# A change to a kernel

A Trainium2 kernel in Tile. Each change is traced through the code before it is run; then its result is given, and at the end why.

## The inputs

From the reference program:

~~~python
D_MODEL = 2048
BATCH = 1
SEQ = 256
DEPTH = 1
GRID_W = 64
D_ATTN = D_MODEL // 2
HEAD_DIM = 128
N_ATTN_HEADS = D_ATTN // HEAD_DIM
WIN_R = 8
WIN_C = 16
D_REC = D_MODEL - D_ATTN
REC_BLOCKS = 8
REC_BLOCK_W = D_REC // REC_BLOCKS
CONV_W = 4
C_RG = 8.0
D_IN_PROJ = 3 * D_ATTN + 2 * D_REC
D_FF = -(-8 * D_MODEL // (3 * 256)) * 256
D_PLE = 256
EPS = 1e-6
NEG_INF = -1e9
GLA_HEADS = 4
GLA_DK = 64
GLA_DV = 128
GLA_GATE_RANK = 16
GLA_TAU = 16.0
GLA_CHUNK = 64
DIL_HEADS = 12
DIL_PATTERNS = ((128, 1), (512, 4), (2048, 16))
ROPE_THETA = 500000.0
ROPE_DIM = HEAD_DIM // 4
MASK_VALUE = -1e30
PEER_HEADS = 8
PEER_NKEYS = 128
PEER_NEXPERTS = PEER_NKEYS * PEER_NKEYS
PEER_QDIM = 256
PEER_TOPK = 16
PEER_TOKEN_BLOCK = 128
GLA_QK_W = GLA_HEADS * GLA_DK
GLA_V_W = GLA_HEADS * GLA_DV
DIL_W = DIL_HEADS * HEAD_DIM
MIX_W = GLA_V_W + DIL_W
IN_SPLITS = (GLA_QK_W, GLA_QK_W, GLA_V_W, GLA_GATE_RANK, GLA_GATE_RANK, GLA_V_W, DIL_W, DIL_W, DIL_W)
IN_W = sum(IN_SPLITS)
def setup_inputs(seed=0):
    out = dict(first_inputs(seed))
    for name, value in second_inputs(seed + 1).items():
        if name != "x":
            out[name + "_2"] = value
    return out
def setup_inputs(seed=0):
    import zlib
    import numpy as np
    out = dict(_drawn_inputs(seed))
    spreads = {}
    factors = {'rpb': 4.123,
     'b_rg_a': 8.0,
     'b_rg_i': 8.0,
     'g_attn_out': 3.862,
     'g_rec_out': 3.746,
     'g_mix_post': 2.938,
     'g_ffn_pre': 3.043,
     'g_ffn_post': 3.99,
     'g_ple_pre': 7.586,
     'g_ple_post': 4.067,
     'norm1_g_2': 5.567,
     'gla_up_f_2': 3.262,
     'gla_bias_f_2': 6.991,
     'gla_up_b_2': 3.577,
     'gla_bias_b_2': 7.076,
     'gla_out_g_2': 25.692,
     'q_norm_g_2': 8.0,
     'k_norm_g_2': 8.0,
     'norm2_g_2': 33.68}
    for name, (base, spread) in spreads.items():
        noise = np.random.default_rng([zlib.crc32(name.encode()), seed]).standard_normal(out[name].shape)
        drawn = base * np.exp(spread * noise) if base else spread * noise
        out[name] = jnp.asarray(drawn.astype(out[name].dtype))
    for name, factor in factors.items():
        out[name] = (out[name] * factor).astype(out[name].dtype)
    return out
~~~

## The kernel

This version passes the check below. Parts that the changes do not touch are left out, as marked.

~~~python
from collections import deque
from contextlib import ExitStack
import concourse.bass as bass
import concourse.tile as tile
from concourse import mybir
from concourse._compat import with_exitstack
F32 = mybir.dt.float32
F32R = mybir.dt.float32r
BF16 = mybir.dt.bfloat16
U32 = mybir.dt.uint32
I32 = mybir.dt.int32
AF = mybir.ActivationFunctionType
ALU = mybir.AluOpType
AX = mybir.AxisListType
PSUM = bass.MemoryType.PSUM
DRAM = bass.MemoryType.DRAM
P = 128
S = 256
D = 2048
NK = D // P
EPS = 1e-6
DFF = 5632
NF = DFF // 512
BIG = 3.0e38
HSCALE = 128.0 ** -0.5
AHEAD = 20
NSLOT = 28
NEV = 7
LOOK = 3
MANUAL = ()
TCKW = {}
WIDE = 2
SKEW = 3
SC0 = 1.7
PB = 1.6
RES = 12
NFILL = 2
GP = 3
DP = 3
V_CW, V_CB, V_BA, V_BI, V_LAM = 0, 32, 40, 56, 72
V_GREC, V_GATT = 88, 96
V_GPRE, V_GFFN, V_GPLE, V_N1, V_N2 = 104, 120, 136, 152, 168
NV = 184
class Prog:
    def __init__(self):
        self.items = []
        self._pre = None
    def pre(self, fn):
        self._pre = fn
    def w(self, src, fn, cols=1024, pool_lo=False):
        self.items.append(("w", src, fn, cols, pool_lo, self._pre))
        self._pre = None
    def wm(self, srcs, fn):
        self.items.append(("wm", srcs, fn))
    def do(self, fn):
        self.items.append(("do", fn))
    def budget(self, b):
        self.items.append(("budget", b))
    def side(self, fn, alone=True):
        self.items.append(("side", fn, alone))
    def join(self):
        self.items.append(("join",))
@with_exitstack
def block_kernel(ctx, tc, a, out, stop=None):
    nc = tc.nc
    te, ve, sc, gp = nc.tensor, nc.vector, nc.scalar, nc.gpsimd
    const = ctx.enter_context(tc.tile_pool(name="const", bufs=1))
    wp = ctx.enter_context(tc.tile_pool(name="wp", bufs=4))
    act = ctx.enter_context(tc.tile_pool(name="act", bufs=NSLOT))
    ev = ctx.enter_context(tc.tile_pool(name="ev", bufs=NEV))
    sm = ctx.enter_context(tc.tile_pool(name="sm", bufs=2))
    ps = ctx.enter_context(tc.tile_pool(name="ps", bufs=4, space=PSUM))
    dr = ctx.enter_context(tc.tile_pool(name="dr", bufs=1, space=DRAM))
    cnt = [0]
    def nm(s):
        cnt[0] += 1
        return f"{s}_{cnt[0]}"
    def slot(shape, s, dt=F32):
        return act.tile(shape, dt, tag="s4", name=nm(s))
    def e2(shape, s, dt=F32):
        return ev.tile(shape, dt, tag="e2", name=nm(s))
    def small(shape, s, dt=F32, bufs=None):
        return sm.tile(shape, dt, tag=s, name=nm(s), bufs=bufs or 2)
    def junk():
        return ev.tile([P, 512], BF16, tag="junk", name=nm("junk"), bufs=2)
    def p_mm(s="mm"):
        return ps.tile([P, 512], F32, tag="mm", name=nm(s), bufs=4)
    def p_tp(shape, s="tp"):
        return ps.tile(shape, F32, tag="tp", name=nm(s), bufs=2)
    def p_at(shape, s="at"):
        return ps.tile(shape, F32, tag="at", name=nm(s), bufs=2)
    def f(ap):
        return ap.bitcast(F32)
    ident = const.tile([P, P], F32, name="ident")
    vec = const.tile([P, NV], F32, name="vec")
    iota = const.tile([P, P], F32, name="iota")
    ones2 = const.tile([P, 2], F32, name="ones2")
    mhalf = const.tile([P, 8], F32, name="mhalf")
    h = [const.tile([P, D], F32, name=f"h{m}") for m in range(2)]
    def hc(m, j):
        return h[m][:, j * 512:(j + 1) * 512]
    def rstd(ssq, n, width, name, r=None):
        t = small([P, n], name + "t")
        ve.tensor_reduce(t, ssq, axis=AX.X, op=ALU.add)
        t2 = small([P, n], name + "u")
        ve.tensor_scalar(t2, t, 1.0 / width, EPS, op0=ALU.mult, op1=ALU.add)
        r = small([P, n], name) if r is None else r
        gp.tensor_tensor(r, t2, mhalf[:, :n], op=ALU.pow)
        return r
    def rsqrt(r, x, n):
        g = small([P, n], "rsg", I32, bufs=4)
        y = small([P, n], "rsy", bufs=4)
        ve.tensor_single_scalar(g, x.bitcast(I32), 1, op=ALU.logical_shift_right)
        ve.tensor_scalar(r.bitcast(I32), g, -1.0, 1597463007.0, op0=ALU.mult, op1=ALU.add)
        for _ in range(3):
            ve.tensor_tensor(y, r, r, op=ALU.mult)
            ve.tensor_tensor(y, y, x, op=ALU.mult)
            ve.tensor_scalar(y, y, -0.5, 1.5, op0=ALU.mult, op1=ALU.add)
            ve.tensor_tensor(r, r, y, op=ALU.mult)
    def hilo(hi, lo, src, g=None):
        if g is None:
            sc.activation(hi, src, AF.Copy)
            ve.tensor_tensor(lo, src, f(hi), op=ALU.subtract)
        else:
            sc.activation(hi, src, AF.Copy, scale=g)
            ve.scalar_tensor_tensor(lo, src, g, f(hi), op0=ALU.mult, op1=ALU.subtract)
    def mm3(pt, xh, xl, wh, wl, first, last):
        te.matmul(pt, xh, wh, start=first, stop=False)
        te.matmul(pt, xh, wl, start=False, stop=False)
        te.matmul(pt, xl, wh, start=False, stop=last)
    prog = Prog()
    def gemm(blocks, kps, kall, src, xt, evac, pool_lo=False, state=None, ncol=512):
        state = {} if state is None else state
        for kp in kps:
            for b in blocks:
                def fn(wh, wl, kp=kp, b=b):
                    if kp == kall[0]:
                        state[b] = [p_mm(), p_mm()]
                    for jj in range(2):
                        for m in range(2):
                            xh, xl = xt(2 * kp + jj, m)
                            c = slice(jj * ncol, (jj + 1) * ncol)
                            mm3(state[b][m][:, :ncol], xh, xl, wh[:, c], wl[:, c],
                                kp == kall[0] and jj == 0, kp == kall[1] and jj == 1)
                prog.w(src(b, kp), fn, pool_lo=pool_lo)
                if kp == kall[1] and evac is not None:
                    prog.do(lambda b=b: evac(b, state[b]))
        return state
    emit = {}
    def units_m(b, kps, kall, xt, state, units, m):
        for kp, (wh, wl) in zip(kps, units):
            for jj in range(2):
                xh, xl = xt(2 * kp + jj, m)
                c = slice(jj * 512, (jj + 1) * 512)
                mm3(state[b][m], xh, xl, wh[:, c], wl[:, c],
                    kp == kall[0] and jj == 0, kp == kall[1] and jj == 1)
    def gemm_tail(b, kps, kall, src, xt, evac_m, bound=None):
        kps = list(kps)
        state = gemm([b], kps[:-SKEW], kall, src, xt, None)
        kps = kps[-SKEW:]
        def fn(units):
            for m in range(2):
                units_m(b, kps, kall, xt, state, units, m)
                if m == 1 and bound is not None:
                    bound.update(0, [0])
                evac_m(b, m, state[b][m])
                if bound is not None:
                    bound.rstd(m)
            if bound is not None:
                emit["fetch"](1)
                bound.update(0, [1])
                emit["fetch"](2)
                bound.update(0, [2, 3])
        prog.wm([src(b, kp) for kp in kps], fn)
    def gemm_head(b, kps, kall, src, xt, evac, bound, then=None):
        kps = list(kps)
        state = {}
        def fn(units):
            state[b] = [p_mm(), p_mm()]
            units_m(b, kps[:SKEW], kall, xt, state, units, 0)
            bound.update(1, range(4))
            while fillers:
                fillers.pop(0)()
            units_m(b, kps[:SKEW], kall, xt, state, units, 1)
            bound.stats()
        prog.wm([src(b, kp) for kp in kps[:SKEW]], fn)
        if then is not None:
            then()
        return gemm([b], kps[SKEW:], kall, src, xt, evac, state=state)
    fillers = []
    class Bound:
        def __init__(self, name, parts, nxt, xt, gcol, late=None):
            self.name, self.parts, self.nxt, self.xt, self.gcol = name, parts, nxt, xt, gcol
            self.late, self.r = late, {}
        def rstd(self, m):
            self.r[m] = rstd(st["post" + self.name][:, m:m + 1], 1, D, "p%d" % m + self.name)
        def update(self, m, js):
            for j in js:
                if j == 1 and self.late is not None:
                    self.late(m)
                ve.scalar_tensor_tensor(hc(m, j), self.parts[j][:, m], self.r[m], hc(m, j),
                                        op0=ALU.mult, op1=ALU.add)
                norm_T_m(self.xt, j, self.gcol, m)
        def stats(self):
            for m in range(2):
                stats(self.nxt, ms=[m])
                first_r(self.nxt, m)
    def both(evac_m):
        def e(b, pts):
            for m in range(2):
                evac_m(b, m, pts[m])
        return e
    class XT:
        def __init__(self, n):
            self.h, self.l, self.n = {}, {}, n
        def alloc(self, j):
            self.h[j] = slot([P, 4, S], "xh", F32R)
            self.l[j] = slot([P, 4, S], "xl", F32R)
            return self.h[j], self.l[j]
        def __call__(self, kt, m):
            j, i = divmod(kt, 4)
            c = slice(m * P, (m + 1) * P)
            return self.h[j][:, i, c], self.l[j][:, i, c]
    def norm_T(xt, j, gcol):
        xh, xl = xt.alloc(j)
        for q in range(2):
            pt = p_tp([P, 2, S])
            for i in range(2):
                kt = 4 * j + 2 * q + i
                for m in range(2):
                    te.transpose(pt[:, i, m * P:(m + 1) * P], h[m][:, kt * P:(kt + 1) * P], ident)
            for i in range(2):
                kt = 4 * j + 2 * q + i
                hilo(xh[:, 2 * q + i], xl[:, 2 * q + i], pt[:, i], vec[:, gcol + kt:gcol + kt + 1])
    def norm_T_m(xt, j, gcol, m):
        if m == 0:
            xt.alloc(j)
        xh, xl = xt.h[j], xt.l[j]
        c = slice(m * P, (m + 1) * P)
        pt = p_tp([P, 4, P])
        for i in range(4):
            te.transpose(pt[:, i], h[m][:, (4 * j + i) * P:(4 * j + i + 1) * P], ident)
        for i in range(4):
            kt = 4 * j + i
            hilo(xh[:, i, c], xl[:, i, c], pt[:, i], vec[:, gcol + kt:gcol + kt + 1])
    def block_T(xt, j, tok):
        xh, xl = xt.alloc(j)
        for q in range(2):
            pt = p_tp([P, 2, S])
            for i in range(2):
                for m in range(2):
                    te.transpose(pt[:, i, m * P:(m + 1) * P],
                                 tok[m][:, (2 * q + i) * P:(2 * q + i + 1) * P], ident)
            hilo(xh[:, 2 * q:2 * q + 2], xl[:, 2 * q:2 * q + 2], pt)
    def evac_scaled(dst, pts, r):
        sc.activation(dst[:, 0], pts[0], AF.Copy, scale=r[:, 0:1])
        return ve.tensor_scalar(dst[:, 1], pts[1], r[:, 1:2], None, op0=ALU.mult)
    def to_channels(tok, cols=4):
        pts = []
        for q in range(cols // 2):
            pt = p_tp([P, 2, S])
            for i in range(2):
                for m in range(2):
                    te.transpose(pt[:, i, m * P:(m + 1) * P],
                                 tok[:, m, (2 * q + i) * P:(2 * q + i + 1) * P], ident)
            pts.append(pt)
        return pts
    st = {}
    xt1 = XT(NK)
    def load0():
        nc.scalar.dma_start(vec, a["vec"])
        ve.memset(ones2, 1.0)
        ve.memset(mhalf, -0.5)
    def load_x():
        with tc.issue_after(st["dma"].ins):
            nc.sync.dma_start(ident, a["ident"])
            nc.sync.dma_start(iota, a["iota"])
            for m in range(2):
                nc.sync.dma_start(h[m], a["x"][m])
    def prep0(kp):
        j, o = divmod(2 * kp, 4)
        if o == 0:
            st["xT", j] = slot([P, 4, S], "xT0")
            xt1.alloc(j)
        t = st["xT", j]
        nc.sync.dma_start(t[:, o:o + 2], a["xT"][:, j, o:o + 2])
        for i in (o, o + 1):
            kt = 4 * j + i
            hilo(xt1.h[j][:, i], xt1.l[j][:, i], t[:, i], vec[:, V_GPRE + kt:V_GPRE + kt + 1])
    def stats(name, js=range(4), ms=range(2)):
        if name not in st:
            st[name] = small([P, 2, 4], "ss" + name, bufs=1)
        for j in js:
            for m in ms:
                sc.activation(junk(), hc(m, j), AF.Square, accum_out=st[name][:, m, j:j + 1])
    def first_r(name, m=None):
        if "r" + name not in st:
            st["r" + name] = small([P, 2], "r" + name, bufs=1)
        for m in (range(2) if m is None else [m]):
            rstd(st[name][:, m:m + 1], 1, D, "q" + name, st["r" + name][:, m:m + 1])
    load0()
    def make_s8():
        lam = vec[:, V_LAM:V_LAM + 16]
        ab, e, w, w2, po, t = (small([P, 16], "lam%d" % i, bufs=1) for i in range(6))
        ve.tensor_scalar(t, lam, -1.0, None, op0=ALU.mult)
        ve.tensor_tensor(ab, lam, t, op=ALU.min)
        sc.activation(e, ab, AF.Exp)
        ve.tensor_scalar(w, e, 2.0, None, op0=ALU.add)
        ve.reciprocal(w2, w)
        ve.tensor_tensor(w, e, w2, op=ALU.mult)
        ve.tensor_tensor(w2, w, w, op=ALU.mult)
        ve.memset(po, 1.0 / 19.0)
        for k in (17, 15, 13, 11, 9, 7, 5, 3, 1):
            ve.tensor_tensor(po, po, w2, op=ALU.mult)
            ve.tensor_scalar(po, po, 1.0 / k, None, op0=ALU.add)
        ve.scalar_tensor_tensor(po, po, 2.0, w, op0=ALU.mult, op1=ALU.mult)
        s8 = const.tile([P, 16], F32, name="s8")
        n8 = const.tile([P, 16], F32, name="n8")
        ve.scalar_tensor_tensor(s8, t, 0.0, po, op0=ALU.max, op1=ALU.add)
        ve.tensor_scalar(s8, s8, 8.0, None, op0=ALU.mult)
# ... lines 321 to 323 left out
    def rec_gen(g):
        xr, yg = st["xr", g], st["yg", g]
        if g == 0:
            with tc.issue_after(st["xr_evac"].ins):
                make_s8()
            yield 2.0
        xc = slot([P, 4, S], "xc")
        for q, pt in enumerate(to_channels(xr)):
            for i in range(2):
                n = 4 * g + 2 * q + i
                y = xc[:, 2 * q + i]
                x = pt[:, i]
                def cw(j, n=n):
                    return vec[:, V_CW + j * 8 + n:V_CW + j * 8 + n + 1]
# ... lines 338 to 345 left out
        for z in range(2):
# ... lines 347 to 350 left out
            for i in range(4):
                n = 4 * g + i
                pt = p_at([P, 2, S])
                te.matmul(pt[:, 0], wa[:, i, 0], xc[:, i], start=True, stop=True)
                te.matmul(pt[:, 1], wa[:, i, 1], xc[:, i], start=True, stop=True)
                zc = z * 8 + n
                sc.activation(rg[z][:, i], pt[:, 0], AF.Sigmoid, bias=vec[:, V_BA + zc:V_BA + zc + 1])
                sc.activation(ig[z][:, i], pt[:, 1], AF.Sigmoid, bias=vec[:, V_BI + zc:V_BI + zc + 1])
                yield 0.9
            gp.tensor_tensor(ig[z], ig[z], xc, op=ALU.mult)
        for z in range(2):
            av[z] = slot([P, 4, S], "av")
# ... lines 363 to 374 left out
        for z in range(2):
# ... lines 376 to 378 left out
            for i in range(4):
# ... lines 380 to 383 left out
                yield 0.6
            hs.append(hz)
        gy = slot([P, 4, S], "gy")
        for q, pt in enumerate(to_channels(yg)):
            sc.activation(gy[:, 2 * q:2 * q + 2], pt, AF.Gelu_apprx_tanh)
            yield 0.6
        gp.tensor_tensor(hs[0], hs[0], hs[1], op=ALU.add)
        ve.tensor_tensor(gy, gy, hs[0], op=ALU.mult)
        yield 1.1
# ... lines 393 to 403 left out
    def channel_sums(sqT):
        gp.tensor_tensor(sqT[:, 0:2], sqT[:, 0:2], sqT[:, 2:4], op=ALU.add)
        gp.tensor_tensor(sqT[:, 0], sqT[:, 0], sqT[:, 1], op=ALU.add)
    def token_sums(sqT, name, g):
        if name not in st:
            st[name] = small([P, 2, 2], name, bufs=1)
        pt = p_at([P, 2, 2])
        for m in range(2):
            te.matmul(pt[:, m], sqT[:, 0, m * P:(m + 1) * P], ones2, start=True, stop=True)
        ve.tensor_copy(st[name][:, :, g:g + 1], pt[:, :, 0:1])
    def softmax_rows(E, negm, s_sb, den):
        for m in range(2):
            sc.activation(E[:, m], s_sb[:, m], AF.Exp, bias=negm[:, m:m + 1], accum_out=den[:, m:m + 1])
    def scale_rows(E, den):
        rd = small([P, 2], "rden", bufs=4)
        ve.reciprocal(rd, den)
        for m in range(2):
            ve.tensor_scalar(E[:, m], E[:, m], rd[:, m:m + 1], None, op0=ALU.mult)
    def probs_T(E):
        pt = p_tp([P, 2, S])
        for kb in range(2):
            for m in range(2):
                te.transpose(pt[:, kb, m * P:(m + 1) * P], E[:, m, kb * P:(kb + 1) * P], ident)
        PT = e2([P, 2, S], "PT")
        sc.activation(PT, pt, AF.Copy)
        return PT
    def attend(v, i, PT):
        pt = p_at([P, S])
        for kb in range(2):
            te.matmul(pt, v[:, kb, i * P:(i + 1) * P], PT[:, kb], start=kb == 0, stop=kb == 1)
        return pt
    def attn1_gen(g):
# ... lines 436 to 438 left out
        for dst, srcb in ((qT, q), (kT, k)):
            for qq, pt in enumerate(to_channels(srcb)):
                if qq:
                    sc.activation(dst[:, 2:4], pt, AF.Copy)
                else:
                    ve.tensor_copy(dst[:, 0:2], pt)
                yield 0.6
# ... lines 446 to 448 left out
        def scores(i):
            if i % 2 == 0:
                bias[i // 2] = slot([P, 2, 2, S], "bias")
                nc.scalar.dma_start(bias[i // 2], a["bias"][2 * g + i // 2])
            pt = p_at([P, 2, S])
            for m in range(2):
                te.matmul(pt[:, m], qT[:, i, m * P:(m + 1) * P], kT[:, i], start=True, stop=True)
            s_sb = e2([P, 2, S], "s_sb")
            mx = small([P, 2], "mx", bufs=4)
            for m in range(2):
# ... lines 459 to 466 left out
        def values(i):
            pt = attend(v, i, PT.pop(i))
            n = 4 * g + i
            hilo(xh[:, i], xl[:, i], pt, vec[:, V_GATT + n:V_GATT + n + 1])
            sc.activation(sqT[:, i], pt, AF.Square)
        yield None
        for i in range(6):
# ... lines 474 to 476 left out
            if 1 <= i <= 4:
                PT[i - 1] = probs_T(pr.pop(i - 1))
                yield 0.3
            if i < 4:
                scores(i)
                yield 1.6
            yield None
        channel_sums(sqT)
        yield None
        yield None
        token_sums(sqT, "ssatt", g)
        yield 0.2
    def evac_in1(key):
        def ev1(b, pts):
            t = slot([P, 2, 512], key[0])
            r = st["rn0"]
            if key[0] == "q":
                if "rq" not in st:
                    st["rq"] = small([P, 2], "rq", bufs=1)
                    ve.tensor_scalar(st["rq"], r, HSCALE, None, op0=ALU.mult)
                r = st["rq"]
            st[key[0] + "_evac"] = evac_scaled(t, pts, r)
            st[key] = t
        return ev1
    order = [("yg", 0), ("xr", 0), ("yg", 1), ("xr", 1)]
    for g in range(2):
        order += [("q", g), ("k", g), ("v", g)]
    for b, key in enumerate(order):
        if b == 0:
            s0 = {}
            for kp in range(8):
                prog.pre(lambda kp=kp: prep0(kp))
                if kp == 6:
                    prog.do(load_x)
                if kp == 7:
                    prog.do(lambda: (stats("n0"), first_r("n0")))
                gemm([b], [kp], (0, 7), lambda b, kp: a["w_in"][b, kp], xt1, evac_in1(key), state=s0)
        else:
            gemm([b], range(8), (0, 7), lambda b, kp: a["w_in"][b, kp], xt1, evac_in1(key))
        if key[0] == "xr":
            prog.side(lambda g=key[1]: rec_gen(g))
        if key[0] == "v":
            prog.side(lambda g=key[1]: attn1_gen(g))
    prog.budget(1.4)
    gb = {}
    def load_gb(name):
        t = [slot([P, 2, 512], "gb") for _ in range(2)]
        for i in range(2):
            nc.scalar.dma_start(t[i], a["gb_" + name][i])
        gb[name] = t
    mix = {}
    prog.do(lambda: load_gb("mix"))
    def evac_rec(b, pts):
        if "rrec" not in st:
            st["rrec"] = rstd(st["ssrec"], 2, 1024, "rrec")
        mix[b] = slot([P, 2, 512], "mix")
        evac_scaled(mix[b], pts, st["rrec"])
    def post_sq(name, b, m, t):
        key = "post" + name
        if key not in st:
            st[key] = small([P, 2, 4], key, bufs=1)
        sc.activation(junk(), t, AF.Square, accum_out=st[key][:, m, b:b + 1])
    def times_g(name, b, dst, src, eng=None):
        (eng or ve).tensor_tensor(dst, src, gb[name][b // 2][:, b % 2], op=ALU.mult)
    def evac_att(b, m, pt):
        if "ratt" not in st:
            st["ratt"] = rstd(st["ssatt"], 2, 1024, "ratt")
        t = mix[b][:, m]
        ve.scalar_tensor_tensor(t, pt, st["ratt"][:, m:m + 1], t, op0=ALU.mult, op1=ALU.add)
        post_sq("mix", b, m, t)
        if b < 3:
            times_g("mix", b, t, t)
    gemm_w = lambda name: (lambda b, kp: a[name][b, kp])
    for b in range(4):
        if b == 0:
            prog.do(lambda: None)
        gemm([b], range(0, 4), (0, 3), gemm_w("w_out"), xtm, evac_rec)
    prog.join()
    xtf = XT(NK)
    pT = XT(2)
    ple = {}
    pdram = dr.tile([4, P, 2, 512], F32, name="pdram")
    def load_p():
        t = slot([P, 2, S], "pT")
        nc.scalar.dma_start(t, a["pT"])
        pT.h[0] = slot([P, 2, S], "ph", F32R)
        pT.l[0] = slot([P, 2, S], "pl", F32R)
        hilo(pT.h[0], pT.l[0], t)
    def proj(blocks, away=False):
        for n, b in enumerate(blocks):
            def fn(wh, wl, b=b, n=n):
                pts = [p_mm(), p_mm()] if n % 2 else [p_at([P, 512]), p_at([P, 512])]
                for jj in range(2):
                    for m in range(2):
                        xh, xl = pT(jj, m)
                        c = slice(jj * 512, (jj + 1) * 512)
                        mm3(pts[m], xh, xl, wh[:, c], wl[:, c], jj == 0, jj == 1)
                def evac():
                    t = slot([P, 2, 512], "ple")
                    for m in range(2):
                        sc.activation(t[:, m], pts[m], AF.Copy)
                    if away:
                        nc.scalar.dma_start(pdram[b], t)
                    else:
                        ple[b] = t
                fillers.append(evac)
            prog.w(a["w_proj"][b, 0], fn)
    def load_ple():
        for b in range(NFILL):
            ple[b] = slot([P, 2, 512], "ple")
            nc.scalar.dma_start(ple[b], pdram[b])
    prog.do(load_p)
    bound1 = Bound("mix", mix, "n1", xtf, V_GFFN, lambda m: times_g("mix", 3, mix[3][:, m], mix[3][:, m], gp))
    for b in range(3):
        gemm([b], range(4, 8), (4, 7), gemm_w("w_out"), xtm, both(evac_att))
    gemm_tail(3, range(4, 8), (4, 7), gemm_w("w_out"), xtm, evac_att, bound1)
    proj(range(0, NFILL), True)
    ffT = XT(44)
    gatep, tokp = {}, {}
    for b in range(NF):
        if b == 0:
            gate = gemm_head(b, range(8), (0, 7), gemm_w("w_gate"), xtf, None, bound1)
        else:
            gate = gemm([b], range(1), (0, 7), gemm_w("w_gate"), xtf, None)
            prog.do(lambda b=b: block_T(ffT, b - 1, tokp.pop(b - 1)))
            gemm([b], range(1, 8), (0, 7), gemm_w("w_gate"), xtf, None, state=gate)
        def evac_gate(b=b, gate=gate):
            gatep[b] = []
            for m in range(2):
                t = e2([P, 512], "silu")
                sc.activation(t, gate[b][m], AF.Silu, scale=st["rn1"][:, m:m + 1])
                gatep[b].append(t)
        prog.do(evac_gate)
        def evac_up(b, pts):
            tok = []
            for m in range(2):
                t = gatep[b][m]
                ve.scalar_tensor_tensor(t, pts[m], st["rn1"][:, m:m + 1], t, op0=ALU.mult, op1=ALU.mult)
                tok.append(t)
            tokp[b] = tok
        gemm([b], range(8), (0, 7), gemm_w("w_up"), xtf, evac_up)
    ffo = {}
    prog.do(lambda: load_gb("ffn"))
    xtp = XT(NK)
    def evac_down(b, m, pt):
        if m == 0:
            ffo[b] = slot([P, 2, 512], "ffo")
        post_sq("ffn", b, m, pt)
        if b < 3:
            times_g("ffn", b, ffo[b][:, m], pt)
        else:
            down_last[m] = pt
    down_last = {}
    bound2 = Bound("ffn", ffo, "n2", xtp, V_GPLE,
                   lambda m: times_g("ffn", 3, ffo[3][:, m], down_last[m]))
    for b in range(3):
        down = gemm([b], range(1), (0, 21), gemm_w("w_down"), ffT, None)
        if b == 0:
            prog.do(lambda: block_T(ffT, NF - 1, tokp.pop(NF - 1)))
# ... lines 636 to 642 left out
    def evac_pgate(b, m, pt):
        t = e2([P, 512], "sig")
        sc.activation(t, pt, AF.Sigmoid, scale=st["rn2"][:, m:m + 1])
        t2 = ple[b][:, m]
        ve.tensor_tensor(t2, t2, t, op=ALU.mult)
        post_sq("ple", b, m, t2)
        if b < 3:
            times_g("ple", b, t2, t2)
# ... lines 651 to 656 left out
    def load_gla():
        st["gc"] = slot([P, 7, P], "gc")
        nc.scalar.dma_start(st["gc"], a["gla_c"])
        st["updiag"] = slot([P, 2, 512], "updiag")
        nc.scalar.dma_start(st["updiag"], a["updiag"])
        st["outg"] = slot([P, 512], "outg")
        nc.scalar.dma_start(st["outg"], a["outg"])
    prog.do(load_gla)
    gdp = {}
    def gd_unit(u):
        def fn(wh, wl):
            if u == 0:
                gdp["p"] = p_mm()
            for i in range(8):
                kt = 8 * u + i
                j, k = divmod(kt, 4)
                xh, xl = xt2.h[j][:, k], xt2.l[j][:, k]
                c = slice(i * P, (i + 1) * P)
                pt = gdp["p"][:, :S]
                te.matmul(pt, wh[:, c], xh, start=kt == 0, stop=False)
                te.matmul(pt, wl[:, c], xh, start=False, stop=False)
                te.matmul(pt, wh[:, c], xl, start=False, stop=kt == 15)
        return fn
    def evac_gd():
        st["gdT"] = e2([P, S], "gdT")
        ve.tensor_copy(st["gdT"], gdp["p"][:, :S])
    def evac_in2(key):
        def e(b, pts):
            t = slot([P, 2, 512], key[0])
            if key[0] == "ra":
                for m in range(2):
                    sc.activation(t[:, m], pts[m], AF.Silu, scale=st["rn3"][:, m:m + 1])
                    gp.tensor_tensor(t[:, m], t[:, m], st["outg"], op=ALU.mult)
            else:
                evac_scaled(t, pts, st["rn3"])
            st[key] = t
        return e
# ... lines 694 to 713 left out
        for _ in range(GP):
# ... lines 715 to 736 left out
    def gla_qk_gen():
        qk = st["qk", 0]
        st["inc"] = {}
        for m in range(2):
# ... lines 741 to 768 left out
            M = slot([P, 4, P], "M")
# ... lines 770 to 848 left out
    def load_dil():
        st["qkg"] = slot([P, 2, P], "qkg")
        nc.scalar.dma_start(st["qkg"], a["qkg"])
        st["cs"] = slot([P, 2, 2, 16], "cs")
        nc.scalar.dma_start(st["cs"], a["rope"])
        st["dm"] = slot([P, 2, 2, S], "dm")
        nc.scalar.dma_start(st["dm"], a["dil"])
# ... lines 856 to 887 left out
        for _ in range(DP):
            yield None
        xT = slot([P, 4, S], "dT")
        for q, pt in enumerate(to_channels(x)):
# ... lines 892 to 955 left out
    def evac_out2(b, pts):
        for m in range(2):
            ve.tensor_tensor(hc(m, b), hc(m, b), pts[m], op=ALU.add)
        norm_T(xt3, b, V_N2)
        stats("n4", js=[b])
        if b == 3:
            first_r("n4")
    xt3 = XT(NK)
# ... lines 964 to 970 left out
    gdram = dr.tile([S, P, P], F32, name="gdram")
    top = {}
    def load_peer():
        for i in range(2):
            t = slot([P, 8, P], "subT")
            nc.scalar.dma_start(t, a["subT"][i])
            st["subT", i] = t
        st["I"] = slot([P, 3, 2, P], "I")
    prog.do(load_peer)
    def evac_query(b, pts):
        t = slot([P, 2, 512], "qry")
        evac_scaled(t, pts, st["rn4"])
        st["qry", b] = t
    def top16(vals, idx, src, tmp):
        ve.max(vals[:, 0:8], src)
        ve.max_index(idx[:, 0:8], vals[:, 0:8], src)
        ve.match_replace(tmp, vals[:, 0:8], src, -BIG)
        ve.max(vals[:, 8:16], tmp)
        ve.max_index(idx[:, 8:16], vals[:, 8:16], tmp)
    NC = 4 * 16 + 12 * 4
    def route_gen(b):
        qry = st["qry", b]
        qT = slot([P, 4, S], "qryT")
        for q, pt in enumerate(to_channels(qry)):
# ... lines 995 to 1002 left out
        for m in range(2):
# ... lines 1004 to 1007 left out
            s_sb = e2([P, 4, P], "scores")
            sc.activation(s_sb, pt, AF.Copy)
            for x in range(4):
                tmp = small([P, P], "toptmp")
# ... lines 1012 to 1017 left out
        for m in range(2):
            for hh in range(2):
                cand = e2([P, 2, NC], "cand")
                r1, r2 = vals[:, m, 2 * hh], vals[:, m, 2 * hh + 1]
                ve.tensor_tensor(cand[:, 0, 0:64].rearrange("p (a b) -> p a b", a=4),
# ... lines 1023 to 1029 left out
        top_s, best = best, small([P, 2, 2, 16], "be")
        ve.tensor_tensor(best, top_s, top_s[:, :, :, 0:1].to_broadcast([P, 2, 2, 16]), op=ALU.subtract)
        sc.activation(best, best, AF.Exp)
        den = small([P, 2, 2], "rtd")
        ve.tensor_reduce(den, best, axis=AX.X, op=ALU.add)
        rd = small([P, 2, 2], "rtr")
        ve.reciprocal(rd, den)
        hs = slice(2 * b * 16, (2 * b + 2) * 16)
        def dst(i):
            return st["I"][:, i, :, hs].rearrange("p m (a s) -> p m a s", a=2)
        ve.tensor_tensor(dst(2), best, rd[:, :, :, None].to_broadcast([P, 2, 2, 16]), op=ALU.mult)
        yield 0.8
        rr = e2([P, 4, 2, 2, 16], "rr", U32)
        ve.tensor_single_scalar(rr[:, 0], pos, 4, op=ALU.logical_shift_right)
        ve.tensor_single_scalar(rr[:, 1], pos, 15, op=ALU.bitwise_and)
        ve.tensor_single_scalar(rr[:, 2], pos, 2, op=ALU.logical_shift_right)
        ve.tensor_single_scalar(rr[:, 3], pos, 3, op=ALU.bitwise_and)
        rf4 = e2([P, 6, 2, 2, 16], "rf")
        ve.tensor_copy(rf4[:, 0:4], rr)
        ve.tensor_scalar(rf4[:, 2], rf4[:, 2], -12.0, None, op0=ALU.add)
        ve.tensor_tensor(rf4[:, 4], rf4[:, 0], rf4[:, 2], op=ALU.max)
        ve.tensor_scalar(rf4[:, 5], rf4[:, 4], 4.0, None, op0=ALU.is_lt)
        ve.tensor_tensor(rf4[:, 1], rf4[:, 1], rf4[:, 3], op=ALU.subtract)
        ve.tensor_tensor(rf4[:, 1], rf4[:, 1], rf4[:, 5], op=ALU.mult)
        ve.tensor_tensor(rf4[:, 5], rf4[:, 1], rf4[:, 3], op=ALU.add)
        yield 1.6
        for c in range(2):
            rf = rf4[:, 4 + c]
            for m in range(2):
                eq = e2([P, 2, 16, 16], "eq")
                for hh in range(2):
                    ve.tensor_tensor(eq[:, hh], rf[:, m, hh, :, None].to_broadcast([P, 16, 16]),
# ... lines 1062 to 1066 left out
    NB = 8
    def scatter_gen():
        T = slot([P, 3, S], "IT")
        for i in range(3):
            pt = p_tp([P, 2, P])
            for m in range(2):
                te.transpose(pt[:, m], st["I"][:, i, m], ident)
            ve.tensor_copy(T[:, i], pt)
            yield 0.4
        gh = slot([P, 2, S], "gh", F32R)
        sc.activation(gh[:, 0], T[:, 2], AF.Copy)
        ve.tensor_tensor(gh[:, 1], T[:, 2], f(gh[:, 0]), op=ALU.subtract)
        io = iota[:, None, :].to_broadcast([P, NB, P])
        def bc(t, t0, n=NB):
            return t[:, t0:t0 + n, None].to_broadcast([P, n, P])
        def place(t0, A, Bs):
            gs = slot([P, NB, P], "gs")
            for q in range(NB // 2):
                pt = (p_at if q % 2 else p_tp)([P, 2, 2, P])
                for i in range(2):
                    t = 2 * q + i
                    te.matmul(pt[:, i], A[:, t], Bs[t // 4][:, t % 4], start=True, stop=True)
                sc.activation(gs[:, 2 * q:2 * q + 2], pt[:, :, 0], AF.Copy)
                ve.tensor_tensor(gs[:, 2 * q:2 * q + 2], gs[:, 2 * q:2 * q + 2], pt[:, :, 1], op=ALU.add)
                if q % 2:
                    yield 0.8
            nc.scalar.dma_start(gdram[t0:t0 + NB].rearrange("t a b -> a t b"), gs)
        prev = None
        for t0 in range(0, S, NB):
            A = slot([P, NB, P], "A", F32R)
            E = slot([P, NB, P], "E")
# ... lines 1098 to 1100 left out
            n = NB // 2
            for i in range(2):
                for j in range(n):
                    sc.activation(Bs[i][:, j, 1], E[:, n * i + j], AF.Copy,
                                  scale=f(gh[:, 1, t0 + n * i + j:t0 + n * i + j + 1]))
                ve.tensor_tensor(Bs[i][:, :, 0], E[:, n * i:n * i + n], bc(f(gh[:, 0]), t0 + n * i, n), op=ALU.mult)
                yield 1.0
            if prev:
                yield from place(*prev)
            ve.tensor_tensor(A, io, bc(T[:, 0], t0), op=ALU.is_equal)
            yield 1.2
            prev = (t0, A, Bs)
        yield None
        yield from place(*prev)
    prog.budget(PB)
    for b in range(4):
        gemm([b], range(8), (0, 7), gemm_w("w_query"), xt3, evac_query)
        prog.side(lambda b=b: route_gen(b))
    prog.side(scatter_gen)
    NEB = 32
    Hb = {}
    hdram = dr.tile([max(AHEAD - RES, 1), P, 2, 512], F32, name="hdram")
    def evac_H(b, pts):
        t = slot([P, 2, 512], "H")
        for m in range(2):
            sc.activation(t[:, m], pts[m], AF.Gelu_apprx_tanh, scale=st["rn4"][:, m:m + 1])
        if RES <= b < AHEAD:
            nc.scalar.dma_start(hdram[b - RES], t)
        else:
            Hb[b] = t
    def H_items(b, pool_lo=False):
        gemm([b], range(8), (0, 7), gemm_w("down"), xt3, evac_H, pool_lo=pool_lo)
    wt = XT(128)
    def gates(i):
        for b in (2 * i, 2 * i + 1):
            if RES <= b < AHEAD:
                Hb[b] = slot([P, 2, 512], "H")
                nc.scalar.dma_start(Hb[b], hdram[b - RES])
            g = slot([P, 2, 512], "G")
            for m in range(2):
                nc.scalar.dma_start(g[:, m], gdram[m * P:(m + 1) * P, 4 * b:4 * b + 4].rearrange("t a b -> t (a b)"))
            ve.tensor_tensor(g, g, Hb[b], op=ALU.mult)
            block_T(wt, b, [g[:, 0], g[:, 1]])
    def evac_up_m(b, m, pt):
        ve.tensor_tensor(hc(m, b), hc(m, b), pt, op=ALU.add)
    def evac_last(b, m, pt):
        evac_up_m(b, m, pt)
        nc.sync.dma_start(out[m, :, b * 512:(b + 1) * 512], hc(m, b))
    def up_src(b, kp):
        return a["up"][kp // 4, b, kp % 4]
    for b in range(AHEAD):
        H_items(b)
    prog.join()
    nxt = AHEAD
    order = list(range(0, RES // 2)) + list(range(AHEAD // 2, NEB // 2)) + list(range(RES // 2, AHEAD // 2))
    prog.do(lambda: gates(order[0]))
    for n, i in enumerate(order):
        last = n == NEB // 2 - 1
        for _ in range(2):
            if nxt < NEB:
                H_items(nxt)
                nxt += 1
        for b in range(4):
            kps, kall = range(4 * i, 4 * i + 4), (4 * i, 4 * i + 3)
            if last and b == 3:
                gemm_tail(b, kps, kall, up_src, wt, evac_last)
            else:
                gemm([b], kps, kall, up_src, wt, both(evac_last if last else evac_up_m))
            if b == 1 and not last:
                prog.do(lambda i=order[n + 1]: gates(i))
    if MANUAL:
        ctx.enter_context(tc.manual_schedule(engines={getattr(mybir.EngineType, e) for e in MANUAL}))
    items = prog.items
    ws = []
    for it in items:
        if it[0] == "w":
            ws.append(it)
        elif it[0] == "wm":
            ws += [("w", src, None, 1024, False, None) for src in it[1]]
    ready = {}
    state = {"next": 0}
    def fetch(n):
        while state["next"] < min(n, len(ws)):
            _, src, _, cols, pool_lo, pre = ws[state["next"]]
            if pre is not None:
                pre()
            raw = wp.tile([P, 1024], F32, tag="raw", name=nm("raw"))
            hi = wp.tile([P, 1024], F32R, tag="whi", name=nm("whi"))
            lo = wp.tile([P, 1024], F32R, tag="wlo", name=nm("wlo"))
            st["dma"] = nc.sync.dma_start(raw[:, :cols], src)
            sc.activation(hi[:, :cols], raw[:, :cols], AF.Copy)
            eng = gp if pool_lo and state["next"] % 2 else ve
            eng.tensor_tensor(lo[:, :cols], raw[:, :cols], f(hi[:, :cols]), op=ALU.subtract)
            ready[state["next"]] = (hi, lo)
            state["next"] += 1
    emit["fetch"] = lambda k: fetch(emit["n"] + k)
    sides = deque()
    budget, credit, n = 1.3, 0.0, 0
    def advance(credit, forced=False):
        k = 0
        while k < min(len(sides), WIDE):
            if k and sides[k][1]:
                break
            if not hasattr(sides[k][0], "__next__"):
                sides[k] = (sides[k][0](), sides[k][1])
            paused = False
            while credit > 0 or forced:
                try:
                    c = next(sides[k][0])
                except StopIteration:
                    del sides[k]
                    break
                if c is None:
                    paused = True
                    break
                credit -= c
            else:
                break
            if paused:
                k += 1
        return credit
    for it in items:
        if it[0] == "w":
            fetch(n + LOOK)
            it[2](*ready.pop(n))
            n += 1
            credit = advance(min(credit + budget, 2 * budget))
        elif it[0] == "wm":
            k = len(it[1])
            fetch(n + k)
            units = [ready.pop(n + i) for i in range(k)]
            n += k
            emit["n"] = n
            it[2](units)
            credit = advance(min(credit + k * budget, 2 * budget))
        elif it[0] == "do":
            it[1]()
        elif it[0] == "budget":
            budget = it[1]
        elif it[0] == "side":
            sides.append((it[1], it[2]))
        elif it[0] == "join":
            k = 0
            while sides:
                advance(0.0, True)
                k += 1
            if k:
                print("join: rounds", k, "at unit", n)
_OUTS = [((2, 128, 2048), "float32")]
def _layout(x):
    import numpy as np
    f32 = np.float32
    def pack(w, groups=None, width=512):
        k, n = w.shape
        if groups is not None:
            w = w[:, groups]
            n = w.shape[1]
        w = w.reshape(k // 256, 2, 128, n // width, width)
        return np.ascontiguousarray(w.transpose(3, 0, 2, 1, 4)).reshape(n // width, k // 256, 128, 2 * width)
    def rng(a, n):
        return list(range(a, a + n))
    d = {}
    xx = x["x"][0]
    d["x"] = xx.reshape(2, 128, D)
    d["xT"] = np.ascontiguousarray(xx.T.reshape(4, 4, 128, S).transpose(2, 0, 1, 3))
    d["pT"] = np.ascontiguousarray(x["p"][0, 0].T.reshape(2, 128, S).transpose(1, 0, 2))
    d["ident"] = np.eye(128, dtype=f32)
    vec = np.zeros((128, NV), f32)
    def chans(v):
        return v.reshape(-1, 128).T
# ... lines 1271 to 1280 left out
    q, k, v, xr, yg = (1024 * i for i in range(5))
    cols = []
    for g in range(2):
        cols += rng(yg + 512 * g, 512) + rng(xr + 512 * g, 512)
    for g in range(2):
        for o in (q, k, v):
            cols += rng(o + 512 * g, 512)
    d["w_in"] = pack(x["w_in"][0], cols)
    wg = np.stack([x["w_rg_a"][0], x["w_rg_i"][0]])
    d["w_rg"] = np.ascontiguousarray(wg.reshape(2, 2, 2, 4, 128, 128).transpose(2, 1, 4, 3, 0, 5))
# ... lines 1291 to 1310 left out
    w2 = x["w_in_2"][0]
    cols = rng(0, 512) + rng(512, 512) + rng(1056, 512)
    for g in range(3):
        for o in (1568, 3104, 4640):
# ... lines 1315 to 1356 left out
def kernel(**inputs):
# ... lines 1358 to 1363 left out
    for name, v in d.items():
        v = np.ascontiguousarray(v)
        arrays[f"in_{name}"] = v
        aps[name] = nc.dram_tensor(f"in_{name}", v.shape, mybir.dt.from_np(v.dtype), kind="ExternalInput").ap()
    o = nc.dram_tensor("out_0", (2, 128, D), F32, kind="ExternalOutput").ap()
# ... lines 1369 to 1373 left out
~~~

## The check

Each version is built for the chip and then run in the instruction-level simulator with its race detector on. The run must end, and the outputs must be finite and agree with the reference within bounds. A version can fail by a data race, a semaphore race, a deadlock, NaN or inf, wrong values, a read of memory that it has not written, or a refusal by the build. The simulator fills memory that was never written with NaN and refuses most reads of bytes that still belong to an earlier tile. Tile gives a tile its slot at its first write; tiles of one tag take their slots in the order in which the code first writes them, while other ready work may be reordered; a deadlock over slots is found when the kernel is built.

## Change 1, to the kernel above

~~~diff
--- before.py
+++ after.py
@@ -35,6 +35,7 @@
 PB = 1.6
 RES = 12
 NFILL = 2
+WARM = 9
 GP = 3
 DP = 3
 V_CW, V_CB, V_BA, V_BI, V_LAM = 0, 32, 40, 56, 72
@@ -47,8 +48,8 @@
         self._pre = None
     def pre(self, fn):
         self._pre = fn
-    def w(self, src, fn, cols=1024, pool_lo=False):
-        self.items.append(("w", src, fn, cols, pool_lo, self._pre))
+    def w(self, src, fn, cols=1024):
+        self.items.append(("w", src, fn, cols, self._pre))
         self._pre = None
     def wm(self, srcs, fn):
         self.items.append(("wm", srcs, fn))
@@ -129,7 +130,7 @@
         te.matmul(pt, xh, wl, start=False, stop=False)
         te.matmul(pt, xl, wh, start=False, stop=last)
     prog = Prog()
-    def gemm(blocks, kps, kall, src, xt, evac, pool_lo=False, state=None, ncol=512):
+    def gemm(blocks, kps, kall, src, xt, evac, state=None, ncol=512):
         state = {} if state is None else state
         for kp in kps:
             for b in blocks:
@@ -142,7 +143,7 @@
                             c = slice(jj * ncol, (jj + 1) * ncol)
                             mm3(state[b][m][:, :ncol], xh, xl, wh[:, c], wl[:, c],
                                 kp == kall[0] and jj == 0, kp == kall[1] and jj == 1)
-                prog.w(src(b, kp), fn, pool_lo=pool_lo)
+                prog.w(src(b, kp), fn)
                 if kp == kall[1] and evac is not None:
                     prog.do(lambda b=b: evac(b, state[b]))
         return state
@@ -271,19 +272,32 @@
         nc.scalar.dma_start(vec, a["vec"])
         ve.memset(ones2, 1.0)
         ve.memset(mhalf, -0.5)
-    def load_x():
-        with tc.issue_after(st["dma"].ins):
+        sc.activation(small([P, 2], "warm"), ones2, AF.Copy)
+        z = e2([P, 512], "z", BF16)
+        ve.memset(z, 0.0)
+        pt = p_at([P, 512])
+        for _ in range(WARM):
+            te.matmul(pt, z[:, :P], z, start=True, stop=True)
+    def load_x(i):
+        m, j = divmod(i, 4)
+        nc.sync.dma_start(hc(m, j), a["x"][m, :, j * 512:(j + 1) * 512])
+        if i == 0:
             nc.sync.dma_start(ident, a["ident"])
             nc.sync.dma_start(iota, a["iota"])
-            for m in range(2):
-                nc.sync.dma_start(h[m], a["x"][m])
+        stats("n0", [j], [m])
+        if i == 7:
+            first_r("n0")
     def prep0(kp):
         j, o = divmod(2 * kp, 4)
         if o == 0:
             st["xT", j] = slot([P, 4, S], "xT0")
             xt1.alloc(j)
         t = st["xT", j]
-        nc.sync.dma_start(t[:, o:o + 2], a["xT"][:, j, o:o + 2])
+        if kp == 0:
+            nc.sync.dma_start(t[:, 0:1], a["xT"][:, 0, 0:1])
+            st["pre1"] = lambda: nc.sync.dma_start(t[:, 1:2], a["xT"][:, 0, 1:2])
+        else:
+            nc.sync.dma_start(t[:, o:o + 2], a["xT"][:, j, o:o + 2])
         for i in (o, o + 1):
             kt = 4 * j + i
             hilo(xt1.h[j][:, i], xt1.l[j][:, i], t[:, i], vec[:, V_GPRE + kt:V_GPRE + kt + 1])
@@ -506,10 +520,12 @@
             s0 = {}
             for kp in range(8):
                 prog.pre(lambda kp=kp: prep0(kp))
+                gemm([b], [kp], (0, 7), lambda b, kp: a["w_in"][b, kp], xt1, None, state=s0)
+        elif b == 1:
+            for kp in range(8):
+                prog.pre(lambda kp=kp: load_x(kp))
                 if kp == 6:
-                    prog.do(load_x)
-                if kp == 7:
-                    prog.do(lambda: (stats("n0"), first_r("n0")))
+                    prog.do(lambda ev=evac_in1(order[0]): ev(0, s0[0]))
                 gemm([b], [kp], (0, 7), lambda b, kp: a["w_in"][b, kp], xt1, evac_in1(key), state=s0)
         else:
             gemm([b], range(8), (0, 7), lambda b, kp: a["w_in"][b, kp], xt1, evac_in1(key))
@@ -1128,8 +1144,8 @@
             nc.scalar.dma_start(hdram[b - RES], t)
         else:
             Hb[b] = t
-    def H_items(b, pool_lo=False):
-        gemm([b], range(8), (0, 7), gemm_w("down"), xt3, evac_H, pool_lo=pool_lo)
+    def H_items(b):
+        gemm([b], range(8), (0, 7), gemm_w("down"), xt3, evac_H)
     wt = XT(128)
     def gates(i):
         for b in (2 * i, 2 * i + 1):
@@ -1176,21 +1192,25 @@
         if it[0] == "w":
             ws.append(it)
         elif it[0] == "wm":
-            ws += [("w", src, None, 1024, False, None) for src in it[1]]
+            ws += [("w", src, None, 1024, None) for src in it[1]]
     ready = {}
     state = {"next": 0}
     def fetch(n):
         while state["next"] < min(n, len(ws)):
-            _, src, _, cols, pool_lo, pre = ws[state["next"]]
+            _, src, _, cols, pre = ws[state["next"]]
             if pre is not None:
                 pre()
             raw = wp.tile([P, 1024], F32, tag="raw", name=nm("raw"))
             hi = wp.tile([P, 1024], F32R, tag="whi", name=nm("whi"))
             lo = wp.tile([P, 1024], F32R, tag="wlo", name=nm("wlo"))
-            st["dma"] = nc.sync.dma_start(raw[:, :cols], src)
-            sc.activation(hi[:, :cols], raw[:, :cols], AF.Copy)
-            eng = gp if pool_lo and state["next"] % 2 else ve
-            eng.tensor_tensor(lo[:, :cols], raw[:, :cols], f(hi[:, :cols]), op=ALU.subtract)
+            parts = [slice(0, cols)] if state["next"] else [slice(0, 512), slice(512, cols)]
+            for i, c in enumerate(parts):
+                if i:
+                    st.pop("pre1")()
+                nc.sync.dma_start(raw[:, c], src[:, c])
+            for c in parts:
+                sc.activation(hi[:, c], raw[:, c], AF.Copy)
+                ve.tensor_tensor(lo[:, c], raw[:, c], f(hi[:, c]), op=ALU.subtract)
             ready[state["next"]] = (hi, lo)
             state["next"] += 1
     emit["fetch"] = lambda k: fetch(emit["n"] + k)
~~~

### Trace

1. The diff, hunk by hunk.
- `WARM = 9`: a new constant, used in `load0`.
- `Prog.w`, `gemm`, `H_items`, `ws`, `fetch`: `pool_lo` leaves the signatures, and the item tuple shrinks to five fields.
- `load0`: a ScalarE copy of `ones2` into a `small` tile tagged "warm", a BF16 tile `z` of tag "e2", a memset of it, and nine matmuls into one `p_at` bank.
- `load_x(i)`: loads one 512-column chunk of `h[m]`, with `ident` and `iota` at i = 0, a per-chunk `stats`, and `first_r` at i = 7.
- `prep0`: for kp = 0 the xT transfer becomes two DMAs, the second stored as `st["pre1"]`.
- The `order` loop: block 0 gets no evacuation of its own. Block 1 carries `load_x` as its pre hooks and evacuates block 0 before its kp = 6, sharing `s0`.
- `fetch`: unit 0 is loaded and split in two halves, and `st.pop("pre1")()` runs between the halves' DMAs.

2. Tuple layout. `w` now appends `("w", src, fn, cols, self._pre)`. The main loop calls `it[2]`, still `fn`. `fetch` unpacks `_, src, _, cols, pre`, five names. The entries made from "wm" are `("w", src, None, 1024, None)`, also five. Both producers match the consumer. No printed caller still passes `pool_lo`.

3. Warm-up operands. `ve.memset(ones2, 1.0)` precedes the copy, so its input is written. `ve.memset(z, 0.0)` precedes the matmuls. `z[:, :P]` is a 128-column stationary operand and `z` a 512-column moving one. Both are BF16, and 512 fp32 outputs fill 2 KiB, the one bank that the Trainium skill's PSUM page allows a matmul. Each has start and stop set. Nothing reads `pt` or the "warm" tile. The "e2" slot already holds tiles of 512 fp32 per partition, so 1 KiB fits. The "warm" tag adds two slots of two fp32 values each, padded by the pool, which is small.

4. Does block 0's evacuation find `st["rn0"]`? Block 1 is units 8 to 15. Processing unit n calls `fetch(n + LOOK)` with LOOK = 3. Unit 13 (block 1, kp = 5) calls `fetch(16)`, so unit 15 is fetched and its pre hook `load_x(7)` has called `first_r("n0")`. The do item for block 0 follows unit 13 and precedes unit 14. The scale exists by two items.

5. `load_x` for i = 0, 3, 7. i = 0 gives (m, j) = (0, 0); i = 3 gives (0, 3); i = 7 gives (1, 3). All eight chunks of `h` are loaded, and each `stats("n0", [j], [m])` follows its own DMA and fills one column of `st["n0"]`. At i = 7 all eight columns are written, so the reductions over [P, 1, 4] read written data. `ident` and `iota` are loaded at unit 8's fetch, before `rec_gen` transposes anything.

6. PSUM tag "mm" has four slots. Block 0 takes two at unit 0 and block 1 takes two at unit 8. Block 2 asks at unit 16, after the do items for block 0 (before unit 14) and block 1 (after unit 15). Both releases depend only on earlier code, so this gives no slot cycle. In tag "s4" the order of first writes stays xT0, xh, xl, then yg, then xr.

7. `rec_gen(0)` uses `st["xr", 0]`, `st["yg", 0]` and `st["xr_evac"]`. Its side item follows block 1's gemm items, whose last do sets `xr_evac`; yg was set two units earlier. Names are present. The unprinted lines of `rec_gen` are not judged.

8. Unit 0 of `fetch`, in emission order. The first call is `fetch(3)` with `state["next"]` at 0. First `pre()` runs `prep0(0)`: j = 0, o = 0, a fresh slot `t` of [P, 4, S].
- `nc.sync.dma_start(t[:, 0:1], a["xT"][:, 0, 0:1])` writes the first 256 columns.
- `st["pre1"] = lambda: ...` emits nothing; it only stores the second DMA.
- `for i in (o, o + 1)` still covers i = 0 and i = 1, and calls `hilo(..., t[:, i], vec[...])` at once.

9. Who writes `t[:, 1]` before the i = 1 `hilo`? Its first instruction is `sc.activation(hi, src, AF.Copy, scale=g)` with `src = t[:, 1]`, bytes 1024 to 2047 of the slot. The only writer is the lambda, which runs at `st.pop("pre1")()` in the `parts` loop of `fetch`. That loop comes after `pre()` has returned. So the trace holds read, read (the `scalar_tensor_tensor` for lo), then write.

10. Could scheduling mend this? Dependencies come from the order of tracing: a read followed by a write gives the later DMA a write-after-read edge, so it must wait for both readers. Ready work may move, but not across that edge. The readers have no producer for these bytes, and `t` is the first "s4" tile, so the slot has no earlier contents either. The ScalarE copy and the VectorE subtraction read memory that nothing has written, on every schedule.

11. Does the wrong data reach anything? `xt1.h[0][:, 1]` and `xt1.l[0][:, 1]` are what `xt(1, m)` returns for unit 0's jj = 1 matmuls, and later for every `w_in` block. NaN would follow into the projections. That is a consequence; the unwritten read precedes it.

12. Remaining places. For kp = 1 to 7 `prep0` keeps its full DMA ahead of `hilo`. The halves of raw, hi and lo in unit 0 are each written before their reads: both DMAs first, then activation and subtract per half. `pre1` is popped exactly once.

13. Weighing. Tuple fields, scale timing, banks and slots close. The one fault is the deferred DMA of `t[:, 1:2]`, traced after its two consumers; it is certain and is met in the first weight unit. The forecast is a read of never-written SBUF at `hilo` for i = 1 of `prep0(0)`, with NaN downstream as a second sign of the same cause.

Verdict before the run: it reads memory that it has not written, or goes out of bounds (chance of passing: 4 in 100).

### Result

The version read memory that it had not written, or went out of bounds.

~~~text
RuntimeError: Attempt to read data for sbuf tensor xT0_4_102 (id: 15) accessed memory that's uninitialized
~~~

## Trying a fix

Steps 8 to 10 found this fault. The message's tensor xT0_4_102 is the first xT0 slot: its 4 is the count after warm, z and at. The message gives no byte range. A repair must trace the column 1 `hilo` after the DMA held in `st["pre1"]`.

~~~diff
--- before.py
+++ after.py
@@ -296,8 +296,11 @@
         if kp == 0:
             nc.sync.dma_start(t[:, 0:1], a["xT"][:, 0, 0:1])
-            st["pre1"] = lambda: nc.sync.dma_start(t[:, 1:2], a["xT"][:, 0, 1:2])
+            def pre1():
+                nc.sync.dma_start(t[:, 1:2], a["xT"][:, 0, 1:2])
+                hilo(xt1.h[0][:, 1], xt1.l[0][:, 1], t[:, 1], vec[:, V_GPRE + 1:V_GPRE + 2])
+            st["pre1"] = pre1
         else:
             nc.sync.dma_start(t[:, o:o + 2], a["xT"][:, j, o:o + 2])
-        for i in (o, o + 1):
+        for i in range(o, o + (2 if kp else 1)):
             kt = 4 * j + i
             hilo(xt1.h[j][:, i], xt1.l[j][:, i], t[:, i], vec[:, V_GPRE + kt:V_GPRE + kt + 1])
~~~

For kp = 0 the loop now covers only i = 0, and `pre1` traces the second DMA before its own `hilo`. Unit 0's matmuls still come after `fetch` has popped it, and the transfer order xT, raw half, xT, raw half stays. No tile or slot is added. The remaining risk is a second fault that this early read hid, in the warm-up, the shared `s0` or a left-out line; steps 4 to 6 make that unlikely. Chance of passing: 91 in 100.

The patched version passed the check.

The patched version passed, so the load of `t[:, 1:2]` now has its `hilo` behind it. It was not run on a chip. This cures the fault: both DMAs of `t` and the two halves of the weight load keep the order that the change asked for, and no part of the change is given up. No other printed load is deferred ahead of its readers. The pass covers the warm-up and the shared `s0` together, neither tested alone.

## Why change 1 failed

The rule is that dependencies are tracked from the access history as the code is traced: in straight code a read gets a wait on a write only if that write is traced before it. Before the change, one DMA of `t[:, o:o + 2]` stood ahead of both `hilo` calls. By the code a chip would be harmed too, since it would split whatever bytes the slot held into `xt1` and feed them to every `w_in` block; not run.

The trace in hindsight. The forecast was right. Steps 8 to 10 decided it, and they hold. Recounted against the code: row 1 of `t` is bytes 1024 to 2047 with S = 256 in fp32, unit 13 calls `fetch(16)`, and "mm" takes two slots per block; all hold. One phrase is false: step 4 says that the scale exists "by two items", but `first_r("n0")` is emitted inside unit 13's own item and the do item for block 0 is the very next one, so the margin is one item; the step's conclusion holds. The failing run settles the unwritten read of the first xT0 tile. The read was refused in the run, so the build had ended: the tuples and names of steps 2 and 4 were found, and the slots of step 6 gave no deadlock. The values in steps 3 and 5 are not settled by that run, which stopped early; the patched version keeps those lines unchanged and passed, which supports both steps. Step 11's spread into the projections was not seen. Step 7 left the unprinted lines of `rec_gen` unjudged. No second fault was named, and none showed.

To carry over. When a load is split and one part is stored in a closure to be emitted later, check that every reader of that part is traced after the closure is called, since in straight code Tile orders a read after a write only if that write is traced before it.
